# A change to a kernel

A Trainium2 kernel in raw Bass. Each change is traced through the code before it is run; then its result is given, and at the end why.

## The inputs

From the reference program:

~~~python
D_MODEL = 2048
BATCH = 1
SEQ = 256
DEPTH = 2
MIX_WIDTH = D_MODEL
N_MIXERS = 4
GROUP_WIDTH = MIX_WIDTH // N_MIXERS
FN_HEADS = 4
FN_HEAD_DIM = GROUP_WIDTH // FN_HEADS
S5_GROUP_CH = 16
S5_GROUPS = GROUP_WIDTH // S5_GROUP_CH
S5_STATE = 64
HEAD_DIM = 128
ATT_HEADS = GROUP_WIDTH // HEAD_DIM
KV_HEADS = ATT_HEADS // 2
Q_BLOCK = 128
GRID_W = 64
ROPE_THETA = 10000.0
AXIS_ROT_DIM = HEAD_DIM // 2
RW_HEAD_DIM = 64
RW_HEADS = GROUP_WIDTH // RW_HEAD_DIM
RW_DECAY_LORA = 32
RW_AICL_LORA = 32
RW_GATE_LORA = 96
RW_GN_EPS = 64e-5
PEER_HEADS = 8
PEER_KEY_DIM = 128
PEER_HALF = PEER_KEY_DIM // 2
PEER_N_KEYS = 128
PEER_EXPERTS = PEER_N_KEYS * PEER_N_KEYS
PEER_TOPK = 16
PEER_CHUNK = 128
NORM_EPS = 1e-6
COL_SIZES = (GROUP_WIDTH, GROUP_WIDTH, ATT_HEADS * HEAD_DIM, KV_HEADS * HEAD_DIM,
             KV_HEADS * HEAD_DIM, GROUP_WIDTH, GROUP_WIDTH, GROUP_WIDTH, GROUP_WIDTH)
PROJ_WIDTH = sum(COL_SIZES)
kernel_name = 'hymba_style_hybrid_encoder_peer'
~~~

The reference program's inputs, by name, type and shape:

~~~text
x: float32 [1, 256, 2048]
norm_mix: float32 [2, 2048]
w_in: float32 [2, 2048, 4096]
fourier_w: float32 [2, 512, 512]
s5_lam_re: float32 [2, 2, 32, 64]
s5_lam_im: float32 [2, 2, 32, 64]
s5_log_step: float32 [2, 2, 32]
s5_b_re: float32 [2, 2, 32, 64, 16]
s5_b_im: float32 [2, 2, 32, 64, 16]
s5_c_re: float32 [2, 2, 32, 16, 64]
s5_c_im: float32 [2, 2, 32, 16, 64]
s5_d: float32 [2, 32, 16]
s5_w_glu: float32 [2, 512, 512]
attn_q_norm: float32 [2, 128]
attn_k_norm: float32 [2, 128]
rwkv_mu: float32 [2, 4, 2, 512]
rwkv_w0: float32 [2, 2, 512]
rwkv_w1: float32 [2, 2, 512, 32]
rwkv_w2: float32 [2, 2, 32, 512]
rwkv_a0: float32 [2, 2, 512]
rwkv_a1: float32 [2, 2, 512, 32]
rwkv_a2: float32 [2, 2, 32, 512]
rwkv_g1: float32 [2, 512, 96]
rwkv_g2: float32 [2, 96, 512]
rwkv_k_k: float32 [2, 512]
rwkv_k_a: float32 [2, 512]
rwkv_r_k: float32 [2, 8, 64]
rwkv_ln_w: float32 [2, 512]
rwkv_ln_b: float32 [2, 512]
branch_norm: float32 [2, 2048]
w_out: float32 [2, 2048, 2048]
norm_ffn: float32 [2, 2048]
peer_w_query: float32 [2, 2048, 1024]
peer_sub_keys: float32 [2, 8, 2, 128, 64]
peer_u: float32 [2, 16384, 2048]
peer_v: float32 [2, 16384, 2048]
~~~

## The kernel

This version passes the check below. Parts that the changes do not touch are left out, as marked.

~~~python
import math
from contextlib import ExitStack
import numpy as np
import concourse.bass as bass
from concourse import mybir
P = 128
F32 = mybir.dt.float32
U32 = mybir.dt.uint32
ALU = mybir.AluOpType
ACT = mybir.ActivationFunctionType
AX = mybir.AxisListType
DEPTH, SEQ, D = 2, 256, 2048
TB = SEQ // P
KT = D // P
# ... lines 15 to 18 left out
NORM_EPS = 1e-6
HEAD = 128
SCALE = HEAD ** -0.5
S5P, S5C, S5G = 64, 16, 32
CH = 32
NCH = SEQ // CH
CPB = P // CH
RH = 64
PEER_H, KEYS, TOPK = 8, 128, 16
EXPERTS = KEYS * KEYS
HALF_K = 8
WRING = 3
TILES = KEYS
SLOTS = 3
RING = 4
SET, SETS, STEPS = 32, 3, 32
DENSE = SEQ - SET * SETS
ROWS_IN = SETS * 2 * STEPS
GROUP = 4
GROUPS = DENSE // GROUP
# ... lines 39 to 45 stand in the diff
T_A, T_B, T_Q, T_K, T_V, T_R, T_RK, T_RV, T_RZ = 0, 4, 8, 12, 14, 16, 20, 24, 28
ROWS = {}
for _name, _n in (("norm_mix", 16), ("norm_ffn", 16), ("mu", 32), ("w0", 8), ("a0", 8), ("k_k", 4), ("k_a", 4),
                  ("r_k", 4), ("ln_w", 4), ("ln_b", 4), ("branch", 16), ("s5_d", 4), ("q_norm", 1), ("k_norm", 1)):
    ROWS[_name] = (sum(n for _, n in ROWS.values()), _n)
NROWS = sum(n for _, n in ROWS.values())
assert NROWS <= P
MIX_TABLES = ("rot", "cos", "sin", "dft_ch", "dft_seq")
def constants(mixing):
    p = np.arange(P)[:, None]
    q = np.arange(P)[None, :]
    parts = {"ident": p == q, "ones": np.ones((P, P)), "heads": p // RH == q // RH}
    half = HEAD // 2
    parts["rot"] = np.where(p == q + half, -1.0, 0.0) + np.where(p == q - half, 1.0, 0.0)
    t = np.arange(SEQ)
    inv = 10000.0 ** (-np.arange(0, half, 2, dtype=np.float32) / half)
    ang = np.concatenate([(t // 64)[:, None] * inv, (t % 64)[:, None] * inv], axis=-1).astype(np.float32)
    parts["cos"] = np.tile(np.cos(ang).T, (2, 1))
    parts["sin"] = np.tile(np.sin(ang).T, (2, 1))
    ch = 2 * np.pi * p * q / P
    s = 1 / math.sqrt(SEQ * P)
    parts["dft_ch"] = np.concatenate([np.cos(ch), np.sin(ch)], 1) * s
    sq = np.concatenate([2 * np.pi * (p + b * P) * t[None, :] / SEQ for b in range(TB)], 1).reshape(P, TB, SEQ)
    parts["dft_seq"] = np.concatenate([np.cos(sq), -np.sin(sq)], 2).reshape(P, TB * 2 * SEQ)
    s16, s32 = p // 16 == q // 16, p // CH == q // CH
    parts["m16U"], parts["m16L"] = s16 & (q > p), s16 & (q < p)
    parts["mXU"], parts["mXL"] = s32 & ~s16 & (q > p), s32 & ~s16 & (q < p)
    parts["m32U"], parts["m32L"] = s32 & (q > p), s32 & (q < p)
    parts["m32Ui"], parts["m32Li"] = s32 & (q >= p), s32 & (q <= p)
    parts["ident64"] = (p % RH) == np.arange(RH)[None, :]
    parts["iota"] = np.tile(np.arange(KEYS)[None, :], (P, 1))
# ... lines 77 to 82 stand in the diff
    parts = {k: v for k, v in parts.items() if (k in MIX_TABLES) == mixing}
    where, at = {}, 0
    for k, v in parts.items():
        where[k] = (at, at + v.shape[1])
        at += v.shape[1]
    return np.concatenate([np.asarray(v, np.float64) for v in parts.values()], 1).astype(np.float32), where
class Steps:
    def __init__(self, engine, own):
        self.engine, self.own, self.count = engine, own, {}
    def __call__(self, instruction, sem=None, wait=True):
        sem = self.own if sem is None else sem
        instruction.then_inc(sem, 1)
        self.count[sem.name] = self.count.get(sem.name, 0) + 1
        if wait:
            self.engine.wait_ge(sem, self.count[sem.name])
def build(nc, t, out):
    _, where = constants(False)
    whole = ExitStack()
    with whole:
        first_sem = []
        def sem(name):
            s = whole.enter_context(nc.semaphore(name))
            first_sem.append(s)
            return s
        def sb(stack, name, shape, dt=F32):
            return stack.enter_context(nc.sbuf_tensor(name, shape, dt))
# ... lines 109 to 111 left out
        consts = sb(whole, "consts", [P, where["eps_gn"][1]])
        pcol = sb(whole, "pcol", [P, NROWS])
        mus = sb(whole, "mus", [P, 16])
        layer_base = sb(whole, "layer_base", [P, 1])
        def c(name, a=None, b=None):
            lo, hi = where[name]
            return consts[:, lo if a is None else lo + a:hi if b is None else lo + b]
        def col(name, i=0, n=1):
            at = ROWS[name][0] + i
            return pcol[:, at:at + n]
        loaded, base_set, stored = sem("loaded"), sem("base_set"), sem("stored")
        with nc.Block() as block:
            @block.sync
            def _(sp):
                sp.dma_start(consts[:], t["consts"]).then_inc(loaded, 16)
                sp.dma_start(x[:], t["x"][0].rearrange("(b p) d -> p b d", p=P)).then_inc(loaded, 16)
                sp.wait_ge(loaded, 32)
            @block.vector
            def _(dve):
# ... lines 131 to 136 stand in the diff
            ycT = sb(rw, "ycT", [P, 16, SEQ])
            low = nc.sbuf_base
            rwT = sb(rw, "rwT", [P, 16, SEQ])
            mix = ExitStack()
            mixT = sb(mix, "mixT", [P, 16, SEQ])
            mixers(nc, t, layer, sem, sb, ps, c, col, x, pcol, mus, mixT, rwT, ycT)
            mix.close()
            arena = sb(rw, "arena", [P, 9 * 1024])
            bank = ps(rw, "bank", [P, 8, 512])
            out_w = {"place": arena[:, 0:8192].rearrange("p (i k n) -> p i k n", i=2, k=HALF_K),
                     "in": [sem(f"out_w_in{i}") for i in range(2)], "used": sem("out_w_used")}
            rwkv(nc, t, layer, sem, sb, bank, c, col, mus, rwT, ycT, arena, out_w)
            KB = 1024
            W = nc.alloc_sbuf_tensor_at("ex_W", [P, TILES, DENSE], F32, offset=low)
            sb(rw, "under_W", [P, (low + 80 * KB - nc.sbuf_base) // 4])
            at = lambda name, shape, kb: nc.alloc_sbuf_tensor_at(name, shape, F32, offset=low + kb * KB)
            query = {"w": at("query_w", [P, WRING, KT, P], 56), "skT": at("skT", [P, PEER_H, KEYS], 4),
                     "sk": at("rt_sk", [P, PEER_H, 2, KEYS // 2], 0), "squares": at("rt_squares", [P, GW], 8),
# ... lines 155 to 161 stand in the diff
                def _(sp):
                    for s in first_sem[kept:]:
                        sp.sem_clear(s)
        with nc.Block() as block:
            @block.sync
            def _(sp):
                sp.dma_start(out[0].rearrange("(b p) d -> p b d", p=P), x[:]).then_inc(stored, 16)
                sp.wait_ge(stored, 16)
PW = 256
PIECES = [T_B // 2, T_B // 2 + 1] + list(range(T_B // 2)) + list(range(T_B // 2 + 2, T_R // 2)) \
    + [T_RZ // 2, T_RZ // 2 + 1] + list(range(T_R // 2, T_RZ // 2))
PARTS = 4
PARTS_BEFORE = 12
PARTS_BATCH = 5
EL = 16
def mixers(nc, t, layer, sem, sb, ps, c, col, x, pcol, mus, mixT, rwT, ycT):
    rows_in, piece_in = sem("pj_rows_in"), [sem(f"pj_piece_in{i}") for i in range(2)]
    rows_T, cols_ready, tables_in = sem("pj_rows_T"), sem("pj_cols_ready"), sem("mix_tables_in")
    h_ready, hT_mm, hT_ready = sem("pj_h_ready"), sem("pj_hT_mm"), sem("pj_hT_ready")
# ... lines 181 to 190 left out
    with ExitStack() as st:
# ... lines 192 to 201 left out
        hT = sb(st, "pj_hT", [P, KT, SEQ])
# ... lines 203 to 213 left out
        bank = ps(st, "pj_bank", [P, 8, 512])
# ... lines 215 to 238 left out
        with nc.Block() as block:
            def rows_load(engine, which):
                for name, src in which:
                    a, n = ROWS[name]
                    r = src[layer]
# ... lines 244 to 247 left out
            def _(sp):
                rows_load(sp, ROW_SRC)
                for i, name in enumerate(("s5_lam_re", "s5_lam_im")):
                    sp.dma_start(srow[32 * i:32 * i + 32, :],
                                 t[name][layer].rearrange("d (g e) p -> (d g) (e p)", e=2)).then_inc(rows_in, 16)
                sp.dma_start(ls2[64:96, :], t["s5_log_step"][layer].rearrange("d (g e) -> (d g) e", e=2))\
                    .then_inc(rows_in, 16)
                for n, u in enumerate(PIECES):
                    if n == 2:
                        for i, name in enumerate(("s5_b_re", "s5_b_im")):
                            sp.dma_start(raw[:, i].rearrange("p (q h) -> p q h", q=32),
                                         t[name][layer].rearrange("d (g e) p h -> (e p) (d g) h", e=2)).then_inc(raw_in, 16)
                        for i, name in enumerate(("s5_c_re", "s5_c_im")):
                            sp.dma_start(raw[:, 2 + i].rearrange("p (q n) -> p q n", q=8),
                                         t[name][layer].rearrange("d (q g) h p -> (g h) (d q) p", q=GT)).then_inc(raw_in, 16)
                        sp.wait_ge(hT_mm, 8)
                        sp.dma_start(wglu, t["s5_w_glu"][layer].rearrange("(k p) n -> p k n", p=P)).then_inc(wglu_in, 16)
                    if n >= 2:
                        sp.wait_ge(piece_mm, n - 1)
                    sp.dma_start(piece[:, n % 2], t["w_in"][layer][:, u * PW:(u + 1) * PW]
# ... lines 268 to 270 left out
                    if n == left + 1:
                        sp.wait_ge(bu_mm, 16)
                        sp.dma_start(wf, t["fourier_w"][layer].rearrange("(k p) n -> p k n", p=P)).then_inc(w_four_in, 16)
            @block.tensor
            def _(pe):
# ... lines 276 to 290 left out
                def parts(first, count):
                    for part in range(first, min(first + count, PARTS * len(PIECES))):
# ... lines 293 to 298 left out
                        for k in range(8 * kh, 8 * kh + 8):
                            mm = mmul(pj_bank[:, n % 2, m * SEQ:m * SEQ + SEQ], piece[:, n % 2, k, m * P:m * P + P],
                                      hT[:, k, :], start=(m == 0 and k == 0), stop=(k == KT - 1), skip_group_check=True)
                        if r == PARTS - 1:
                            mm.then_inc(piece_mm, 1)
                parts(0, 4)
                pe.wait_ge(raw_in, 64)
                pe.wait_ge(exp_ready, 8)
                for u in range(8):
# ... lines 308 to 316 left out
                    parts(4 + u, 1)
# ... lines 318 to 344 left out
                for i in range(len(order)):
                    for half in range(2):
                        parts(PARTS_BEFORE + PARTS_BATCH * i + PARTS_BATCH // 2 * half, PARTS_BATCH // 2 + half)
# ... lines 348 to 369 left out
                parts(PARTS * left, PARTS)
# ... lines 371 to 408 left out
                parts(PARTS * left + PARTS, PARTS)
# ... lines 410 to 435 left out
                parts(PARTS * left + 2 * PARTS, PARTS)
# ... lines 437 to 528 left out
            def _(dve):
# ... lines 530 to 544 left out
                for b in range(TB):
                    for q in range(4):
                        dve.wait_ge(hT_mm, 4 * b + q + 1)
                        do(V.tensor_tensor(hT[:, 4 * q:4 * q + 4, b * P:b * P + P],
# ... lines 549 to 636 left out
                for i, (ct, d) in enumerate(order):
                    q0 = d * 16 + ct * 4
                    e = slice(None, None, -1) if d else slice(None)
                    dve.wait_ge(table_ready, i + 1)
                    for half in range(2):
                        js = slice(2 * half, 2 * half + 2)
# ... lines 643 to 683 left out
                do(V.tensor_reduce(st8[:, 0], S.rearrange("p h b n -> p (h b) n"), AX.X, ALU.max))
# ... lines 685 to 694 left out
    V, src = nc.vector, rwT[:, 4 * kind + i, :]
# ... lines 696 to 702 left out
def out_piece(nc, t, layer, out_w, engine, i):
    n, kh = OUT_PIECES[i]
    engine.dma_start(out_w["place"][:, i % 2], t["w_out"][layer][kh * HALF_K * P:(kh + 1) * HALF_K * P, n * GW:(n + 1) * GW]
# ... lines 706 to 716 left out
def rwkv(nc, t, layer, sem, sb, bank, c, col, mus, rwT, ycT, arena, out_w):
# ... lines 718 to 733 left out
    with ExitStack() as st:
# ... lines 735 to 738 left out
        low = sb(st, "rw_low", [P, SEQ])
# ... lines 740 to 756 left out
        mats = {n: arena[:, 1024 * i:1024 * i + 1024].rearrange("p (d j k) -> p d j k", d=2, j=4)
                for i, n in enumerate(("NT", "NTo", "Rb", "Aak", "Rk", "N", "N2T", "N2", "W"))}
# ... lines 759 to 775 left out
        with nc.Block() as block:
            @block.sync
            def _(sp):
                for d in range(2):
                    sp.dma_start(w1[:, :, 32 * d:32 * d + 32], t["rwkv_w1"][layer, d].rearrange("(k p) n -> p k n", p=P))\
                        .then_inc(w_in, 16)
                    sp.dma_start(w1[:, :, 64 + 32 * d:96 + 32 * d],
                                 t["rwkv_a1"][layer, d].rearrange("(k p) n -> p k n", p=P)).then_inc(w_in, 16)
                sp.dma_start(g1[:], t["rwkv_g1"][layer].rearrange("(k p) n -> p k n", p=P)).then_inc(w_in, 16)
                for d in range(2):
                    sp.dma_start(w2[32 * d:32 * d + 32, :], t["rwkv_w2"][layer, d]).then_inc(up_in, 16)
                    sp.dma_start(w2[64 + 32 * d:96 + 32 * d, :], t["rwkv_a2"][layer, d]).then_inc(up_in, 16)
                sp.dma_start(g2[:], t["rwkv_g2"][layer]).then_inc(up_in, 16)
                sp.wait_ge(pe_ev, at(PE_EV, GT - 1, "gh1"))
                for i in range(EARLY + 2):
                    if i >= 2:
                        sp.wait_ge(out_w["used"], i - 1)
                    out_piece(nc, t, layer, out_w, sp, i)
            @block.tensor
            def _(pe):
# ... lines 796 to 807 left out
                for i in range(GT):
# ... lines 809 to 818 left out
                    for u in range(4):
                        mmul(bank[:, u, 0:SEQ], w2[32 * u:32 * u + 32, i * P:i * P + P], low[32 * u:32 * u + 32, :],
# ... lines 821 to 825 left out
                for i in range(GT):
# ... lines 827 to 838 left out
                    def pairs(d, left, banks):
                        for b in range(TB):
                            for e in range(2):
                                r = slice(RH * e, RH * e + RH)
# ... lines 843 to 856 left out
                    for d in range(2):
                        dve(("pa1", "pc0")[d])
                        for b in range(TB):
                            for e in range(2):
                                r = slice(RH * e, RH * e + RH)
# ... lines 862 to 889 left out
                    for d in range(2):
                        ev(product(d, 4 + d, mats["N2"], mats["W"]))
# ... lines 892 to 894 left out
                    for d in range(2):
                        act(f"sq4{d}")
                        dve(f"w2{d}")
                        ev(product(d, d, mats["N4"], mats["W"]))
                    for d in range(2):
                        ev(product(d, 2 + d, mats["N4T"], mats["N4"]))
                    for d in range(2):
                        act(f"sq8{d}")
                        dve(f"w4{d}")
                        ev(product(d, 4 + d, mats["N8"], mats["W"]))
                    for d in range(2):
                        dve(f"w8{d}")
                        ev(product(d, d, mats["W"], R))
# ... lines 908 to 910 left out
                    for d in range(2):
                        act(f"no{d}")
                        ev(product(d, 4 + d, mats["W"], Yo))
                    if not last:
                        head_sums(i + 1, 1)
                    for d in range(2):
                        dve(f"z{d}")
                        for b in range(TB):
                            for e in range(2):
                                j, rows = 2 * e + b, slice(RH * e, RH * e + RH)
# ... lines 921 to 928 left out
                    for d in range(2):
# ... lines 930 to 932 left out
                        for b in range(TB):
                            for e in range(2):
                                rows = slice(RH * e, RH * e + RH)
                                for step in ("G", "H: U", "H: V"):
                                    for q in range(CPB):
                                        j, k = 2 * e + b, slice(CH * q, CH * q + CH)
# ... lines 939 to 951 left out
                for n in range(NCH):
                    pe.wait_ge(state_ready, n + 1)
                    if n < NCH - 1:
                        for q in range(Q):
                            for e in range(2):
                                r = slice(RH * e, RH * e + RH)
# ... lines 958 to 960 left out
                    for q in range(Q):
# ... lines 962 to 964 left out
                        for e in range(2):
                            r = slice(RH * e, RH * e + RH)
# ... lines 967 to 989 left out
            def _(act):
# ... lines 991 to 993 left out
                do(A.activation(low[0:64, :], bank[0:64, 0, 0:SEQ], ACT.Tanh), low_out)
                do(A.copy(low[64:128, :], bank[64:128, 0, 0:SEQ]), low_out)
# ... lines 996 to 1060 left out
            def _(dve):
# ... lines 1062 to 1089 left out
                def prepare_2(i):
# ... lines 1091 to 1099 left out
                    for d in range(2):
                        o = slice(None, None, -1) if d else slice(None)
# ... lines 1102 to 1133 left out
                for i in range(GT):
# ... lines 1135 to 1142 left out
                    for name, d, b0 in (("pa", 0, 0), ("pa", 1, 2), ("pc", 0, 4), ("pc", 1, 0)):
                        w = "UL"[d]
                        pe(f"{name}{d}")
                        if name == "pa":
# ... lines 1147 to 1149 left out
                            do(V.tensor_tensor(mats["W"][:, d], mats["NT"][:, d],
# ... lines 1151 to 1161 left out
                    def grow(name):
                        for d in range(2):
                            pe(f"{name}{d}")
                            do(V.tensor_tensor(jk(mats["W"], d), bank[:, (0 if name == "w4" else 4) + d, :],
                                               jk(mats["W"], d), ALU.add), dve_ev, wait=False)
# ... lines 1167 to 1226 left out
def query_piece(nc, t, layer, query, engine, h):
    engine.dma_start(query["w"][:, h % WRING], t["peer_w_query"][layer][:, h * P:(h + 1) * P]
                     .rearrange("(k p) n -> p k n", p=P)).then_inc(query["w_in"][h % WRING], 16)
def query_products(nc, query, bank, hT, h, first, last):
    for k in range(first, last):
        mm = nc.tensor.matmul(bank[:, h % 2, 0:SEQ], query["w"][:, h % WRING, k, :], hT[k // 4][:, k % 4, :], start=(k == 0),
                              stop=(k == KT - 1), skip_group_check=True)
    return mm
def route(nc, t, layer, sem, sb, bank, c, col, x, ycT, hT, query, out_w):
# ... lines 1236 to 1239 left out
    with ExitStack() as st:
        sk, skT, rms, squares = query["sk"], query["skT"], query["rms"], query["squares"]
        ssq = sb(st, "rt_ssq", [P, 2, 4])
        with nc.Block() as block:
            @block.sync
            def _(sp):
                sp.dma_start(sk[:], t["peer_sub_keys"][layer].rearrange("h e k d -> k h e d")).then_inc(small_in, 16)
                for i in range(EARLY + 2, len(OUT_PIECES)):
                    sp.wait_ge(out_w["used"], i - 1)
                    out_piece(nc, t, layer, out_w, sp, i)
                for h in range(WRING):
                    query_piece(nc, t, layer, query, sp, h)
            @block.tensor
            def _(pe):
# ... lines 1254 to 1275 left out
                pe.wait_ge(query["w_in"][0], 16)
                pe.wait_ge(hT_ready, 2)
                query_products(nc, query, bank, hT, 0, 0, 8)
                turn(3)
                pe.wait_ge(hT_ready, 3)
                query_products(nc, query, bank, hT, 0, 8, 12)
# ... lines 1282 to 1297 left out
            def _(dve):
                do = Steps(dve, dve_own)
                V = nc.vector
                def turned(g):
                    dve.wait_ge(turn_mm, g + 1)
                    a = 6 if g == 3 else out_bank(g)
                    do(V.tensor_tensor(hT[g].rearrange("p k (b s) -> p b k s", b=TB),
                                       bank[:, a:a + 2, :].rearrange("p b (k s) -> p b k s", k=4),
                                       col("norm_ffn", 4 * g, 4).unsqueeze(1).unsqueeze(3).to_broadcast([P, TB, 4, P]),
                                       ALU.mult), hT_ready)
                for g in range(4):
                    if g == 3:
                        turned(0)
                        turned(1)
                    dve.wait_ge(out_w["used"], 5 + g)
                    for b in range(TB):
                        xs = x[:, b, g * GW:(g + 1) * GW]
                        do(V.tensor_tensor(xs, bank[:, out_bank(g) + b, :], xs, ALU.add), x_added)
                turned(2)
                turned(3)
                dve.wait_ge(sums_ready, 8)
# ... lines 1319 to 1327 stand in the diff
    best_ready, exp_ready, picks_ready, picks_mm, picks_out = [sem("ex_" + n) for n in ("best", "exp", "picks", "picks_mm",
                                                                                     "picks_out")]
    hot_ready, gates_mm, gates_put, gates_times, tile_times = [sem("ex_" + n) for n in ("hot", "gates_mm", "gates_put",
# ... lines 1331 to 1336 stand in the diff
        at = lambda name, shape, kb, dt=F32: nc.alloc_sbuf_tensor_at(name, shape, dt, offset=int(low + kb * 1024))
        qT, wide = at("ex_qT", [P, 2, SEQ], 10), at("ex_rms_w", [P, TB, P], 12)
        score = at("score", [P, TB * PEER_H, 2, KEYS], 40)
        ring = sb(st, "ex_tile", [P, SLOTS, KT * P])
        place = sb(st, "ex_row", [P, RING, D])
        h_wide = sb(st, "ex_h_wide", [P, D])
        four = sb(st, "ex_four", [P, 4, P])
        scratch = nc.sbuf_base
        sums = sb(st, "ex_sums", [P, D])
        hot1 = sb(st, "ex_hot1", [P, 2, GROUP, KEYS])
        before_hot = nc.sbuf_base
        hot2 = sb(st, "ex_hot2", [P, 2, GROUP, KEYS])
        act_w = sb(st, "ex_gelu", [P, 2, DENSE])
# ... lines 1350 to 1355 stand in the diff
        over = lambda name, shape, kb, dt=F32: nc.alloc_sbuf_tensor_at(name, shape, dt, offset=int(scratch + kb * 1024))
        left, cand = over("ex_left", [P, 256], 0), over("ex_cand", [P, TOPK, TOPK], 1)
        hot = over("ex_match", [P, 2, TOPK, TOPK], 2)
        rows_f = over("ex_rows_f", [P, PEER_H, TOPK], 4)
        top_v = over("ex_top_v", [P, 2, TOPK], 5)
        top_i = over("ex_top_i", [P, 2, TOPK], 5.125, U32)
        top_f = over("ex_top_f", [P, 2, TOPK], 5.25)
        pos = over("ex_pos", [P, TOPK], 5.375, U32)
        half_u = over("ex_half_u", [P, 2, TOPK], 5.5, U32)
        half_f = over("ex_half_f", [P, 2, TOPK], 5.625)
        total = over("ex_total", [P, TB, 2, PEER_H], 5.75)
        picks = nc.alloc_sbuf_tensor_at("ex_picks", [P, TB, 3, PEER_H, TOPK], F32, offset=before_hot)
# ... lines 1368 to 1373 stand in the diff
                def u_tile(i, slot, free):
# ... lines 1375 to 1384 stand in the diff
                    query_piece(nc, t, layer, query, sp, h)
                whole_laps = TILES // SLOTS
                for i in range(SLOTS):
                    u_tile(i, i, None)
                with sp.Fori(1, whole_laps) as lap:
                    for e in range(SLOTS):
# ... lines 1391 to 1408 stand in the diff
                    for half in range(2):
                        nc.gpsimd.indirect_dma_start(
                            out=place[:, n % RING, half * D // 2:(half + 1) * D // 2], out_offset=None,
# ... lines 1412 to 1417 stand in the diff
                def scores(h):
                    pe.wait_ge(q_out, h + 1)
                    if h:
                        pe.wait_ge(score_out, 2 * h)
                    for b in range(TB):
                        for e in range(2):
                            r = slice(64 * e, 64 * e + 64)
                            mm = mmul(bank[:, 2 + e, b * P:b * P + P], qT[r, h % 2, b * P:b * P + P],
                                      query["skT"][r, h, :], start=(b == 0), stop=True, skip_group_check=True)
                    mm.then_inc(score_mm, 1)
                for h in range(PEER_H):
                    pe.wait_ge(query["w_in"][h % WRING], 16 * (h // WRING + 1))
                    query_products(nc, query, bank, hT, h, 0 if h else 12, KT).then_inc(q_mm, 1)
                    if h == 4:
                        pe.wait_ge(rms_wide, 1)
                        for b in range(TB):
                            mm = tr(bank[:, 7, b * P:b * P + P], wide[:, b, :], c("ident"))
                        mm.then_inc(rms_mm, 1)
                    if h != 1:
                        scores(max(h - 1, 0))
                scores(PEER_H - 1)
                def tile(j):
                    pe.wait_ge(tile_in[j % SLOTS], 16 * (j // SLOTS + 1))
# ... lines 1441 to 1445 left out
                    for k in range(KT):
                        if j == 0 and k % 4 == 0:
                            pe.wait_ge(h_scaled, k // 4 + 1)
                        mm = mmul(o, ring[:, j % SLOTS, k * P:k * P + P], hT[k // 4][:, k % 4, 0:DENSE], start=(k == 0),
                                  stop=(k == KT - 1))
                    mm.then_inc(tile_mm, 1)
                def gates(g):
                    pe.wait_ge(hot_ready, g + 1)
                    if g >= len(G_BANKS):
                        pe.wait_ge(gates_times, g - len(G_BANKS) + 1)
                    for i in range(GROUP):
                        mm = mmul(bank[:, G_BANKS[g % len(G_BANKS)], i * KEYS:i * KEYS + KEYS], hot2[:, g % 2, i, :],
# ... lines 1458 to 1470 left out
                def fold(s, n):
                    pe.wait_ge(sums_ready, s + 1)
                    r = slice(SET * (s + 1), SET * (s + 2))
# ... lines 1474 to 1481 left out
                for j in range(TILES):
                    if 0 <= j - WIDEN_0 < 4:
                        widen(0, j - WIDEN_0)
                    if j == FIRST - 2:
                        pe.wait_ge(picks_ready, TB)
                        pe.wait_ge(wide_out, 3)
                        for i in range(3):
                            for b in range(TB):
                                n = min(P, DENSE - b * P)
                                mm = tr(bank[:, 6, i * DENSE + b * P:i * DENSE + b * P + n],
                                        picks[0:n, b, i].rearrange("p h k -> p (h k)"), c("ident")[0:n, 0:n])
                        mm.then_inc(picks_mm, 1)
                    if 0 <= j - FIRST < GROUPS:
                        gates(j - FIRST)
                    if 0 <= j - WIDEN_1 < 4:
                        widen(1, j - WIDEN_1)
                    if 0 <= j - FOLD_0 < 4:
                        fold(0, j - FOLD_0)
                    tile(j)
# ... lines 1501 to 1507 stand in the diff
                        widen(2, j - WIDEN_2)
                    if j - FOLD_1 in (0, 2, 4, 6):
                        fold(1, (j - FOLD_1) // 2)
                    for m in range(KT):
                        at_, lo = OUT_BANKS[m // 3], m % 3 * DENSE
                        if j == 0 and m % 3 == 0 and at_ in A_BANKS:
                            pe.wait_ge(tile_out, TILES)
                        mm = mmul(bank[:, at_, lo:lo + DENSE], ring[:, i % SLOTS, m * P:m * P + P], W[:, j, :],
                                  start=(j == 0 and m % 3 == 0), stop=(j == TILES - 1), skip_group_check=True)
                        if j == TILES - 1 and (m % 3 == 2 or m == KT - 1):
                            mm.then_inc(out_mm, 1)
                    if j < TILES - 1:
                        mm.then_inc(tile_mm, 1)
                for n in range(4):
                    fold(2, n)
                for n in range(2 * 4):
                    g, b = divmod(n, 2)
                    count = min(P, DENSE - b * P)
                    pe.wait_ge(out_out, max((4 * g + 3) // 3, n % 6 if n < 6 else 0) + 1)
# ... lines 1527 to 1533 left out
            def _(act):
                A = nc.scalar
                def scores_out(h):
                    act.wait_ge(score_mm, h + 1)
                    for b in range(TB):
                        A.activation(score[:, b * PEER_H + h], bank[:, 2:4, b * P:b * P + P], ACT.Copy,
                                     scale=query["rms"][:, 2, b:b + 1]).then_inc(score_out, 1)
# ... lines 1541 to 1546 left out
                def tile(j):
                    act.wait_ge(tile_mm, j + 1)
                    a = bank[:, A_BANKS[j % len(A_BANKS)], 0:DENSE]
                    n = min(max(j - FIRST + 1, 0) * GROUP, DENSE)
                    if n:
                        if j >= FIRST + 2:
                            act.wait_ge(tile_times, j - FIRST - 1)
                        last = A.activation(act_w[:, j % 2, 0:n], a[:, 0:n], ACT.Gelu)
                    if n < DENSE:
                        last = A.activation(W[:, j, n:DENSE], a[:, n:DENSE], ACT.Gelu)
# ... lines 1557 to 1561 left out
                def four_times(s, g):
                    a = DENSE + SET * s
                    A.copy(four[:].rearrange("p k (q s) -> p k q s", q=4),
                           hT[g][:, :, a:a + SET].unsqueeze(2).to_broadcast([P, 4, 4, SET])).then_inc(four_ready, 1)
# ... lines 1566 to 1575 left out
                for j in range(TILES):
                    if j == EXPS_1:
                        exps(1)
                    if j == FIRST - 4:
                        exps(0)
                    if j == FIRST - 2:
                        act.wait_ge(picks_mm, 1)
                        A.copy(picksT[:].rearrange("p a s -> p (a s)"), bank[:, 6, 0:3 * DENSE]).then_inc(picks_out, 1)
                    g = j - FIRST
                    if 0 <= g < GROUPS:
                        act.wait_ge(gates_mm, g + 1)
                        src = bank[:, G_BANKS[g % len(G_BANKS)], :].rearrange("p (c e) -> p e c", c=GROUP)
                        A.copy(W[:, j:TILES, GROUP * g:GROUP * g + GROUP], src[:, j:TILES, :]).then_inc(gates_put, 1)
# ... lines 1589 to 1596 left out
                    if served(j - 1) < STEPS <= served(j):
# ... lines 1598 to 1609 left out
            def _(dve):
# ... lines 1611 to 1619 left out
                def find(b, h):
# ... lines 1621 to 1633 left out
                    do(V.tensor_tensor(hot[:], half_f[:].unsqueeze(3).to_broadcast(three),
                                       c("iota", 0, TOPK).unsqueeze(1).unsqueeze(1).to_broadcast(three), ALU.is_equal))
                    do(V.tensor_tensor(hot[:], hot[:], top_f[:].unsqueeze(2).to_broadcast(three), ALU.mult))
                    do(V.tensor_reduce(picks[:, b, 0:2, h, :], hot[:], AX.X, ALU.add))
# ... lines 1638 to 1641 left out
                def share(b):
                    g = picks[:, b, 2]
                    dve.wait_ge(exp_ready, 2 - b)
                    do(V.tensor_reduce(total[:, b, 0], g, AX.X, ALU.add))
# ... lines 1646 to 1648 left out
                own = lambda s: slice(SET * (s + 1), SET * (s + 2))
                quarter = lambda q: slice(SET * q, SET * q + SET)
                def rows_of():
                    do(V.tensor_scalar(half_on[:], layer_base[:], 0.5, None, ALU.add), wait=False)
                    do(V.scalar_tensor_tensor(rows_f[:], picks[:, 1, 0], float(KEYS), picks[:, 1, 1], ALU.mult, ALU.add))
                    flat = rows_f[:].rearrange("p h k -> p (h k)")
                    for s in range(SETS):
                        for q in range(4):
                            for half, base in enumerate((layer_base, half_on)):
                                V.tensor_scalar(rows[quarter(q), s, half, :], flat[own(s), STEPS * q:STEPS * q + STEPS],
                                                base[own(s), :], 2.0, ALU.add, ALU.mult).then_inc(rows_ready, 1)
                def shares_of():
                    flat = picks[:, 1, 2].rearrange("p h k -> p (h k)")
                    for s in range(SETS):
                        for q in range(4):
                            do(V.tensor_copy(share_w[quarter(q), s, :], flat[own(s), STEPS * q:STEPS * q + STEPS]),
                               wait=(s == SETS - 1 and q == 3))
                def one_hot(g):
                    for i in range(GROUP):
                        n = GROUP * g + i
                        V.tensor_scalar(hot2[:, g % 2, i, :], c("iota"), picksT[:, 1, n:n + 1], None, ALU.is_equal)
# ... lines 1670 to 1675 stand in the diff
                    if step == 0 and table == 0:
                        dve.wait_ge(wide_out, 4 * s + 4)
                    if step == 0 and table == 1:
                        dve.wait_ge(gelu_ready, s + 1)
                        do(V.tensor_tensor(weight[:], dot_gelu[:], share_w[:, s, :], ALU.mult))
                        if s:
                            dve.wait_ge(fold_mm, 4 * s)
                    dve.wait_ge(row_in[n % RING], layer * (32 * ROWS_IN // RING) + 32 * (n // RING + 1))
                    if table == 0:
                        V.tensor_tensor_reduce(out=row, in0=row, in1=h_wide[:], scale=1.0, scalar=0.0, op0=ALU.mult,
                                               op1=ALU.add, accum_out=dot[:, step:step + 1]).then_inc(place_free, 1)
                    elif step == 0:
                        V.tensor_scalar(sums[:], row, weight[:, 0:1], None, ALU.mult).then_inc(place_free, 1)
                    else:
                        dve.wait_ge(place_free, n)
                        V.scalar_tensor_tensor(sums[:], row, weight[:, step:step + 1], sums[:], ALU.mult, ALU.add)\
                            .then_inc(place_free, 1)
                    if step == STEPS - 1:
                        dve.wait_ge(place_free, n + 1)
# ... lines 1695 to 1699 left out
                for b in range(TB):
                    do(V.tensor_copy(wide[:, b, :], query["rms"][:, 2, b:b + 1].to_broadcast([P, P])),
                       rms_wide if b else None, wait=False)
                for h in range(PEER_H):
                    find(1, h)
                    if h == 4:
                        dve.wait_ge(rms_mm, 1)
                        dve.wait_ge(q_mm, PEER_H)
                        for g in range(4):
                            do(V.tensor_tensor(hT[g], hT[g], bank[:, 7, 0:SEQ].unsqueeze(1).to_broadcast([P, 4, SEQ]),
                                               ALU.mult), h_scaled, wait=False)
                over_best(1)
                rows_of()
                for h in range(PEER_H):
                    find(0, h)
                    if h == 3:
                        share(1)
                        shares_of()
                    for n in range(2 * h, 2 * h + 2):
                        serve(n)
                over_best(0)
# ... lines 1721 to 1726 stand in the diff
                for j in range(FIRST, TILES):
                    g = j - FIRST
                    if 0 <= j - FOLD_0 < 4:
                        fold_add(0, j - FOLD_0)
                    if g < GROUPS:
                        dve.wait_ge(gates_put, g + 1)
                        dve.wait_ge(tile_out, j)
                        src = bank[:, G_BANKS[g % len(G_BANKS)], :].rearrange("p (c e) -> p e c", c=GROUP)
                        w = W[:, 0:j, GROUP * g:GROUP * g + GROUP]
                        V.tensor_tensor(w, w, src[:, 0:j, :], ALU.mult).then_inc(gates_times, 1)
                    n = min((g + 1) * GROUP, DENSE)
                    dve.wait_ge(tile_out, j + 1)
                    V.tensor_tensor(W[:, j, 0:n], W[:, j, 0:n], act_w[:, j % 2, 0:n], ALU.mult).then_inc(tile_times, 1)
                    if g + 2 < GROUPS:
# ... lines 1741 to 1746 stand in the diff
                    serve(n)
                for n in range(4):
                    fold_add(2, n)
                for n in range(2 * 4):
                    g, b = divmod(n, 2)
                    count = min(P, DENSE - b * P)
                    dve.wait_ge(back_mm, n + 1)
                    xs = x[0:count, b, g * GW:g * GW + GW]
                    V.tensor_tensor(xs, bank[0:count, OUT_BANKS[n % 6], :], xs, ALU.add).then_inc(x_added, 1)
                V.tensor_scalar(layer_base[:], layer_base[:], float(EXPERTS), None, ALU.add).then_inc(x_added, 1)
                dve.wait_ge(x_added, 2 * 4 + 1)
                dve.wait_ge(fold_added, 4 * SETS)
_INS = ["x", "norm_mix", "w_in", "fourier_w", "s5_lam_re", "s5_lam_im", "s5_log_step", "s5_b_re", "s5_b_im", "s5_c_re",
        "s5_c_im", "s5_d", "s5_w_glu", "attn_q_norm", "attn_k_norm", "rwkv_mu", "rwkv_w0", "rwkv_w1", "rwkv_w2", "rwkv_a0",
        "rwkv_a1", "rwkv_a2", "rwkv_g1", "rwkv_g2", "rwkv_k_k", "rwkv_k_a", "rwkv_r_k", "rwkv_ln_w", "rwkv_ln_b",
        "branch_norm", "w_out", "norm_ffn", "peer_w_query", "peer_sub_keys", "peer_u", "peer_v"]
def kernel(**inputs):
    import concourse.bacc as bacc
    from concourse.bass_utils import run_bass_kernel_spmd
    nc = bacc.Bacc("TRN2", target_bir_lowering=False, num_devices=1)
    arrays = {f"in_{n}": np.ascontiguousarray(inputs[n]) for n in _INS}
    u = np.asarray(inputs["peer_u"]).reshape(DEPTH, TILES, KEYS, KT, P)
# ... lines 1769 to 1775 left out
~~~

## The check

Each version is built for the chip and then run in the instruction-level simulator with its race detector on. The run must end, and the outputs must be finite and agree with the reference within bounds. A version can fail by a data race, a semaphore race, a deadlock, NaN or inf, wrong values, a read of memory that it has not written, or a refusal by the build. The simulator fills memory that was never written with NaN and refuses most reads of bytes that still belong to an earlier tile.

## Change 1, to the kernel above

~~~diff
--- before.py
+++ after.py
@@ -39,7 +39,7 @@
 FIRST = 64
 BEFORE = 30
 WIDEN_0, EXPS_1, WIDEN_1, FOLD_0 = 2, 16, 90, 114
-WIDEN_2, FOLD_1, FOLD_1_AT = 36, 80, 152
+WIDEN_2, FOLD_1, FOLD_1_AT = 28, 64, 151
 A_BANKS = (4, 5, 3)
 G_BANKS = (0, 1, 2)
 OUT_BANKS = (0, 1, 2, 3, 4, 5)
@@ -77,6 +77,7 @@
     parts["fold"] = (p % SET) == np.arange(SET)[None, :]
     parts["even"] = (p // S5C) % 2 == 0
     parts["odd"] = (p // S5C) % 2 == 1
+    parts["lane"] = p
     parts["eps"] = np.full((P, 1), NORM_EPS)
     parts["eps_kk"] = np.full((P, 1), 1e-12)
     parts["eps_gn"] = np.full((P, 1), 64e-5)
@@ -131,6 +132,7 @@
                 dve.memset(layer_base[:], 0.0).then_inc(base_set, 1)
                 dve.wait_ge(base_set, 1)
         row_in = [sem(f"row_in{i}") for i in range(RING)]
+        v_in = [sem(f"v_in{i}") for i in range(SLOTS)]
         kept = len(first_sem)
         with nc.Fori(0, DEPTH) as layer:
             rw = ExitStack()
@@ -155,7 +157,7 @@
                      "rms": sb(rw, "rms", [P, 3, TB]), "w_in": [sem(f"query_in{i}") for i in range(WRING)]}
             hT = [ycT[:, 4 * g:4 * g + 4] for g in range(4)]
             route(nc, t, layer, sem, sb, bank, c, col, x, ycT, hT, query, out_w)
-            experts(nc, t, layer, sem, sb, bank, c, x, hT, query, W, low, layer_base, row_in)
+            experts(nc, t, layer, sem, sb, bank, c, x, hT, query, W, low, layer_base, row_in, v_in)
             rw.close()
             with nc.Block() as block:
                 @block.sync
@@ -1319,9 +1321,13 @@
                 do(V.tensor_reduce(rms[:, 0], ssq[:], AX.X, ALU.add), sum_ready)
                 dve.wait_ge(rms_ready, 1)
                 do(V.reciprocal(rms[:, 2], rms[:, 1]))
+NOWHERE = 65536.0
+CHUNK = 8
+def rows_ahead(j):
+    return min(served(TILES - SLOTS - 1) + RING - 1 + j, ROWS_IN)
 def served(j):
     return BEFORE + max(j - FIRST + 1, 0) * 9 // 10
-def experts(nc, t, layer, sem, sb, bank, c, x, hT, query, W, low, layer_base, row_in):
+def experts(nc, t, layer, sem, sb, bank, c, x, hT, query, W, low, layer_base, row_in, v_in):
     q_mm, q_out, score_mm, score_out = [sem("ex_" + n) for n in ("q_mm", "q_out", "score_mm", "score_out")]
     rms_wide, rms_mm, h_scaled = sem("ex_rms_wide"), sem("ex_rms_mm"), sem("ex_h_scaled")
     tile_in, tile_mm, tile_out = [sem(f"ex_tile_in{i}") for i in range(SLOTS)], sem("ex_tile_mm"), sem("ex_tile_out")
@@ -1331,6 +1337,7 @@
                                                                                       "gates_times", "tile_times")]
     four_ready, rows_ready, place_free, dots_ready, gelu_ready, sums_ready = [sem("ex_" + n) for n in ("four", "rows", "place_free", "dots",
                                                                                           "gelu", "sums")]
+    index_ready = sem("ex_index")
     wide_mm, wide_out, fold_mm, fold_added = [sem("ex_" + n) for n in ("wide_mm", "wide_out", "fold_mm", "fold_added")]
     out_mm, out_out, back_mm, x_added, dve_own = [sem("ex_" + n) for n in ("out_mm", "out_out", "back_mm", "x_added", "dve")]
     with ExitStack() as st:
@@ -1350,6 +1357,8 @@
         picksT = sb(st, "ex_picksT", [P, 3, DENSE])
         rows = sb(st, "ex_rows", [P, SETS, 2, STEPS], U32)
         half_on = sb(st, "ex_half_on", [P, 1])
+        weighty, expert = sb(st, "ex_weighty", [P, TILES]), sb(st, "ex_expert", [P, TILES])
+        wanted = sb(st, "ex_wanted", [P, TILES], U32)
         share_w = sb(st, "ex_share", [P, SETS, STEPS])
         dot, dot_gelu = sb(st, "ex_dot", [P, STEPS]), sb(st, "ex_dot_gelu", [P, STEPS])
         weight = sb(st, "ex_weight", [P, STEPS])
@@ -1368,6 +1377,7 @@
         best = nc.alloc_sbuf_tensor_at("ex_best", [P, TB, PEER_H, TOPK], F32, offset=before_hot + 3072)
         outT = W[:, 0:KT, :]
         tables = [t[n].rearrange("l e (h d) -> (l e h) d", h=2) for n in ("peer_u", "peer_v")]
+        v_rows = t["peer_v"].rearrange("l e d -> (l e) d")
         with nc.Block() as block:
             @block.sync
             def _(sp):
@@ -1375,10 +1385,6 @@
                     if free is not None:
                         sp.wait_ge(tile_mm, free)
                     sp.dma_start(ring[:, slot, :], t["peer_uT"][layer, i].rearrange("p k e -> p (k e)"))\
-                        .then_inc(tile_in[slot], 16)
-                def v_tile(i, slot, free):
-                    sp.wait_ge(tile_mm, free)
-                    sp.dma_start(ring[:, slot, :], t["peer_v"].rearrange("l (i e) d -> l i e d", e=KEYS)[layer, i])\
                         .then_inc(tile_in[slot], 16)
                 for h in range(WRING, PEER_H):
                     sp.wait_ge(q_mm, h - WRING + 1)
@@ -1391,18 +1397,9 @@
                         u_tile(lap * SLOTS + e, e, lap * SLOTS + (e + 1 - SLOTS))
                 for i in range(whole_laps * SLOTS, TILES):
                     u_tile(i, i % SLOTS, i + 1 - SLOTS)
-                ahead = SLOTS - TILES % SLOTS
-                for i in range(ahead):
-                    v_tile(i, (TILES + i) % SLOTS, TILES + i + 1 - SLOTS)
-                with sp.Fori(0, (TILES - ahead) // SLOTS) as lap:
-                    for e in range(SLOTS):
-                        v_tile(lap * SLOTS + (ahead + e), e, lap * SLOTS + (TILES + ahead + e + 1 - SLOTS))
-                for i in range(ahead + (TILES - ahead) // SLOTS * SLOTS, TILES):
-                    v_tile(i, (TILES + i) % SLOTS, TILES + i + 1 - SLOTS)
             @block.gpsimd
             def _(pool):
-                pool.wait_ge(rows_ready, SETS * 4 * 2)
-                for n in range(ROWS_IN):
+                def gather(n):
                     s, table, step = n // (2 * STEPS), n // STEPS % 2, n % STEPS
                     if n >= RING:
                         pool.wait_ge(place_free, n - RING + 1)
@@ -1412,6 +1409,22 @@
                             in_=tables[table][:, :],
                             in_offset=bass.IndirectOffsetOnAxis(ap=rows[:, s, half, step:step + 1], axis=0))\
                             .then_inc(row_in[n % RING], 16)
+                def v_tile(j):
+                    slot = (TILES + j) % SLOTS
+                    if j % CHUNK == 0:
+                        pool.wait_ge(index_ready, j // CHUNK + 1)
+                    pool.wait_ge(tile_mm, TILES + j + 1 - SLOTS)
+                    nc.gpsimd.indirect_dma_start(
+                        out=ring[:, slot, :], out_offset=None, in_=v_rows[:, :],
+                        in_offset=bass.IndirectOffsetOnAxis(ap=wanted[:, j:j + 1], axis=0),
+                        bounds_check=DEPTH * EXPERTS - 1, oob_is_err=False).then_inc(v_in[slot], 16)
+                pool.wait_ge(rows_ready, SETS * 4 * 2)
+                for n in range(rows_ahead(0)):
+                    gather(n)
+                for j in range(TILES):
+                    v_tile(j)
+                    for n in range(rows_ahead(j), rows_ahead(j + 1)):
+                        gather(n)
             @block.tensor
             def _(pe):
                 mmul, tr = nc.tensor.matmul, nc.tensor.transpose
@@ -1501,7 +1514,7 @@
                 pe.wait_ge(gates_times, GROUPS)
                 for j in range(TILES):
                     i = TILES + j
-                    pe.wait_ge(tile_in[i % SLOTS], 16 * (i // SLOTS + 1))
+                    pe.wait_ge(v_in[i % SLOTS], layer * (16 * ((TILES - 1 - j % SLOTS) // SLOTS + 1)) + 16 * (j // SLOTS + 1))
                     if j >= FIRST:
                         pe.wait_ge(tile_times, j - FIRST + 1)
                     if 0 <= j - WIDEN_2 < 4:
@@ -1670,6 +1683,13 @@
                         mm = V.tensor_scalar(hot1[:, g % 2, i, :], c("iota"), picksT[:, 0, n:n + 1],
                                              picksT[:, 2, n:n + 1], ALU.is_equal, ALU.mult)
                     mm.then_inc(hot_ready, 1)
+                def want(i):
+                    some = slice(CHUNK * i, CHUNK * i + CHUNK)
+                    dve.wait_ge(gates_times, GROUPS)
+                    dve.wait_ge(tile_times, max(CHUNK * i + CHUNK - FIRST, 1))
+                    do(V.tensor_reduce(weighty[:, some], W[:, some, :], AX.X, ALU.max, apply_absolute_value=True))
+                    do(V.tensor_scalar(weighty[:, some], weighty[:, some], 0.0, NOWHERE, ALU.is_equal, ALU.mult))
+                    V.tensor_tensor(wanted[:, some], weighty[:, some], expert[:, some], ALU.add).then_inc(index_ready, 1)
                 def serve(n):
                     s, table, step = n // (2 * STEPS), n // STEPS % 2, n % STEPS
                     row = place[:, n % RING, :]
@@ -1721,6 +1741,8 @@
                 for n in range(2 * PEER_H, served(FIRST - 1)):
                     serve(n)
                 share(0)
+                do(V.tensor_scalar(expert[:], c("iota"), float(KEYS), c("lane"), ALU.mult, ALU.add))
+                do(V.tensor_scalar(expert[:], expert[:], layer_base[:], None, ALU.add))
                 dve.wait_ge(picks_out, 1)
                 one_hot(0)
                 one_hot(1)
@@ -1741,6 +1763,10 @@
                         one_hot(g + 2)
                     for n in range(served(j - 1), served(j)):
                         serve(n)
+                    if 0 <= g - GROUPS < (FIRST + GROUPS) // CHUNK:
+                        want(g - GROUPS)
+                for i in range((FIRST + GROUPS) // CHUNK, TILES // CHUNK):
+                    want(i)
                 for n in range(served(TILES - 1), ROWS_IN):
                     if n - FOLD_1_AT in (0, 2, 4, 6):
                         fold_add(1, (n - FOLD_1_AT) // 2)
~~~

### Trace

1. The diff, in order.
 - Constants: WIDEN_2 36→28, FOLD_1 80→64, FOLD_1_AT 152→151.
 - `parts["lane"] = p`: one new column in `consts`.
 - `v_in`: three semaphores made before `kept`, so never cleared; passed into `experts`.
 - `NOWHERE`, `CHUNK`, `rows_ahead`; semaphore `index_ready`, made after `kept`.
 - SBUF `weighty`, `expert`, `wanted`, 512 B per partition each; DRAM view `v_rows`.
 - The sync queue loses every `v_tile`. The gpsimd queue gains them as indirect DMAs, interleaved with the row gathers.
 - PE's second pass waits on `v_in` instead of `tile_in`.
 - DVE gains `want` and two instructions that make `expert`.

2. Space. Growth is 1536 B plus 4 B of consts.
 - consts has 384+1024+64+128+32+6 = 1638 columns, 6552 B.
 - Up to `low`: x 16384, consts 6552, pcol 488, mus 64, layer_base 4, ycT 16384, together 39876 B.
 - W's region ends at low+81920 = 121796; rms makes 121820.
 - experts: ring 24576, place 32768, h_wide 8192, four 2048, sums 8192, hot1 and hot2 8192, act_w 1280, picksT 1920, rows 768, half_on 4, the new three 1536, share_w 384, dots and weight 384, together 90244 B.
 - Total 212064 against about 212800 (about 224 less 16 KiB, by the Trainium skill's SBUF page). About 750 B remain, and padding small tensors to 32 B takes roughly 100. The declaration of x stands in left-out lines; its shape follows from its uses. It fits.

3. Index values. `expert` = iota·128 + lane, then + layer_base: partition p, column j holds 128j + p + 16384·layer. The old view `"l (i e) d"` with e = 128 puts the same row on partition e. Does each step see its input? Both writes go through `do`, which waits. `lane` arrives with consts; `layer_base` is set at the start and raised at a layer's end under an `x_added` wait. For a dead row the index is at least 65536 and at most 98303, exact in fp32 and above the bound 32767, so it is skipped with `oob_is_err=False`. The U32 output from DVE has the form of `rows`.

4. What does a skipped row leave in the ring? Slots 0 to 2 were fully written by u tiles, and later by partial v tiles. The stale bytes are finite weights, and the matching partition of `W[:, j, :]` is zero for all 160 tokens, since `weighty` is the maximum absolute value over them. Zero times finite adds nothing. No unwritten byte is read.

5. Is W final when `want` reads it? `want(0)` runs at j=104 (g=40), after the last gate multiply at j=103. It waits `gates_times >= 40`. Chunk 8 (tiles 64–71) waits `tile_times >= 8`, tile 71's multiply. `want(12)`, at j=116, covers tiles 96–103 and waits 40. `want(15)` waits 64, the last. ACT's writes to these tiles were ordered by `dve.wait_ge(tile_out, j + 1)` and `gates_put` earlier on the same queue. The reduce and compare use `do` waits, and the third instruction alone increments `index_ready`. The DVE read-after-write hazard is covered.

6. Is W overwritten by outT while `want` still reads? The last read precedes index_ready=16, which gates v_tile(120) onward; PE waits their `v_in`, and out_mm comes after the final products. The chain is closed.

7. Ring reuse. v_tile(j) uses slot (128+j)%3 and waits `tile_mm >= 126+j`. The previous user is global tile 125+j, whose completion makes the count 126+j. v_tile(0) waits 126; v_tile(60) waits 186; v_tile(127) waits 254, supplied by second-pass j=125. The missing increment at j=127 is not needed.

8. `v_in` counts. Slots get 43, 43 and 42 loads per layer: (127−r)//3+1 for r=0,1,2 gives 43, 43, 42. At layer 1, j=0: 688+16. Could one wait be met by a mixture of two DMAs? v_tile(j+3) is issued only after PE finished j, which waited for j's full 16. One DMA per slot semaphore is in flight. `tile_in` now carries u loads only, and its first-pass waits are unchanged.

9. Gpsimd order: can it stall the first pass? served(124) = 30+54 = 84, so rows_ahead(0) = 87 and gathers 0–86 precede v_tile(0). DVE serves through served(127) = 30+57 = 87 rows, so it never needs gather 87 before `want(13..15)`. The gather of n=86 needs place_free 83, met at j=124. Gathers 87 to 90 need place_free 84 to 87, all given by the loop. No cycle here.

10. Second pass. v_tile(k) is followed by gather(87+k). When PE stands at j, v tiles up to j+2 can issue, hence gathers up to 89+j, provided DVE serves.
 - widen(2) at j=28: gathers reach 117, so the dots of set 1, ending at n=95, can finish.
 - DVE stops at n=128 until wide_out is 12, from PE j=28–31. The pool then blocks at gather(132), after v_tile(45). PE reaches 31.
 - fold(1,0) at j=64 needs sums of n=127: gather 127 follows v_tile(40). DVE's fold_add at n=151 blocks the pool at gather(155), after v_tile(68); PE reaches 64.
 - The pairs n=153/j=66, 155/68, 157/70 block after v_tile 70, 72, 74, each beyond the PE tile.
 - In reverse, fold(1,3) at j=70 with fold_add(1,1) at n=153 needs gathers to 152, after v_tile(65); 72 are possible.
 - n=160 needs fold_mm 8 from j=70; gather(164) comes after v_tile(77). Rows end at v_tile(104).
 The bodies of widen, fold and fold_add, and ACT's second-pass order, are left out; nothing printed closes a cycle.

11. Other reuse. `place` keeps its `place_free` waits, unaffected by interleaving. `hT` reads and PE's reads of W are unchanged. `wanted` is rewritten in layer 1 only after the block ended, with all v_in waits passed. SWDGE indirect DMA on gpsimd is allowed by the Trainium skill's DMA page; destination partitions are distinct. `wanted` columns are read after their chunk's index_ready, and later chunks write other columns.

12. Weighing. The riskiest access is PE's read of a partly gathered ring slot: the `v_in` wait orders it, the initial u load gives finite bytes, and zero W removes them. The next risk is a cycle through the interleaved gpsimd queue; the counts leave at least several tiles of slack around widen(2) and fold(1). SBUF is tight but fits. Forecast: it should pass, with residual doubt over left-out fold and widen waits.

Verdict before the run: it passes the check (chance of passing: 77 in 100).

### Result

The version passed the check. It also gave the right result on a Trainium2 chip.

## Why change 1 passed

A near version failed with a semaphore race:

~~~text
SemaphoreRace: Pool (I-14536) drains, which waits for semaphore $221 ex_v_in1 to reach 1344, the software DGE's count for the DMAs it queued on it, but the semaphore is at 672 after being decremented or cleared without a dma_reset: on hardware Pool is still waiting (dma_reset the semaphore before clearing it).
~~~

From that version to this one:

~~~diff
--- before.py
+++ after.py
@@ -133,4 +133,5 @@
                 dve.wait_ge(base_set, 1)
         row_in = [sem(f"row_in{i}") for i in range(RING)]
+        v_in = [sem(f"v_in{i}") for i in range(SLOTS)]
         kept = len(first_sem)
         with nc.Fori(0, DEPTH) as layer:
@@ -157,5 +158,5 @@
             hT = [ycT[:, 4 * g:4 * g + 4] for g in range(4)]
             route(nc, t, layer, sem, sb, bank, c, col, x, ycT, hT, query, out_w)
-            experts(nc, t, layer, sem, sb, bank, c, x, hT, query, W, low, layer_base, row_in)
+            experts(nc, t, layer, sem, sb, bank, c, x, hT, query, W, low, layer_base, row_in, v_in)
             rw.close()
             with nc.Block() as block:
@@ -1327,5 +1328,5 @@
 def served(j):
     return BEFORE + max(j - FIRST + 1, 0) * 9 // 10
-def experts(nc, t, layer, sem, sb, bank, c, x, hT, query, W, low, layer_base, row_in):
+def experts(nc, t, layer, sem, sb, bank, c, x, hT, query, W, low, layer_base, row_in, v_in):
     q_mm, q_out, score_mm, score_out = [sem("ex_" + n) for n in ("q_mm", "q_out", "score_mm", "score_out")]
     rms_wide, rms_mm, h_scaled = sem("ex_rms_wide"), sem("ex_rms_mm"), sem("ex_h_scaled")
@@ -1337,5 +1338,5 @@
     four_ready, rows_ready, place_free, dots_ready, gelu_ready, sums_ready = [sem("ex_" + n) for n in ("four", "rows", "place_free", "dots",
                                                                                           "gelu", "sums")]
-    v_in, index_ready = [sem(f"ex_v_in{i}") for i in range(SLOTS)], sem("ex_index")
+    index_ready = sem("ex_index")
     wide_mm, wide_out, fold_mm, fold_added = [sem("ex_" + n) for n in ("wide_mm", "wide_out", "fold_mm", "fold_added")]
     out_mm, out_out, back_mm, x_added, dve_own = [sem("ex_" + n) for n in ("out_mm", "out_out", "back_mm", "x_added", "dve")]
@@ -1514,5 +1515,5 @@
                 for j in range(TILES):
                     i = TILES + j
-                    pe.wait_ge(v_in[i % SLOTS], 16 * (j // SLOTS + 1))
+                    pe.wait_ge(v_in[i % SLOTS], layer * (16 * ((TILES - 1 - j % SLOTS) // SLOTS + 1)) + 16 * (j // SLOTS + 1))
                     if j >= FIRST:
                         pe.wait_ge(tile_times, j - FIRST + 1)
~~~

The riskiest place is the reuse of `v_in` across the two layers, because the gpsimd queue now loads the ring by software-generated DMAs. The layer ends with `for s in first_sem[kept:]` and `sp.sem_clear(s)`. Here `v_in` is made before `kept = len(first_sem)`, so it is never cleared, and PE waits for `layer * (16 * ((TILES - 1 - j % SLOTS) // SLOTS + 1))` on top of the count within the layer.

The near version made the semaphores inside `experts`, after `kept`, and waited only for `16 * (j // SLOTS + 1)`. Slot 1 takes j = 2, 5, ..., 125, which is 42 loads and 672 per layer. The message shows that total: Pool's drain expects 1344, two layers of 672, but finds 672 because the first layer's count was cleared. The rule comes from the message: the software DGE keeps its own running count, so its semaphore must not be cleared without a `dma_reset`. `row_in` was already kept and waited on this way in the kernel before the change.

Skipped rows are safe as well: the u tiles left finite bytes in each slot, and a row is skipped only where `W[:, j, :]` is zero for every token.

The trace in hindsight. The outcome was foreseen. Step 8 decided it with the layer offset, and step 1 noted that `v_in` is "never cleared"; neither gave the reason, the software DGE's own count.

Step 7 is false in "v_tile(127) waits 254, supplied by second-pass j=125": 128 + 127 + 1 - 3 is 253, supplied by j=124.

Step 9 is false in "needs place_free 83, met at j=124": served(122) is 30 + 53 = 83, so it is met at j=122.

Step 10 rested on left-out `widen`, `fold` and `fold_add` bodies. The run settles that no cycle closes there, and that the SBUF total of step 2 is accepted.

To carry over. When loads move to gpsimd DMAs inside a layer loop, check whether their completion semaphores are cleared between layers without a `dma_reset`. If they are kept instead, check that each wait adds the exact per-slot count of the earlier layers.
